# A change to a kernel

A Trainium2 kernel in raw Bass. Each change is traced through the code before it is run; then its result is given, and at the end why.

## The inputs

From the reference program:

~~~python
D_MODEL = 1024
BATCH = 1
SEQ = 1024
DEPTH = 2
N_MIXERS = 2
HEAD_DIM = 64
N_ATTN_HEADS = D_MODEL // (2 * HEAD_DIM)
ATTN_QK_DIM = 2 * N_ATTN_HEADS * HEAD_DIM
ATTN_V_DIM = N_ATTN_HEADS * 2 * HEAD_DIM
NA_HEADS = D_MODEL // HEAD_DIM
GRID_W = 64
NA_KH = 8
NA_KW = 16
D_FF = 2816
CONV_W = 3
Q_BLOCK = 128
LN_EPS = 1e-5
RMS_EPS = 1e-5
kernel_name = "hybrid_diffattn_natten_convffn_deepnorm"
_drawn_inputs = setup_inputs
def setup_inputs(seed: int = 0) -> dict:
    key = jax.random.key(seed)
    ks = jax.random.split(key, 20)
    n_a = (DEPTH + 1) // 2
    n_b = DEPTH // 2
    beta = (8.0 * DEPTH) ** -0.25
    sd = D_MODEL ** -0.5
    nrm = jax.random.normal
    x = nrm(ks[0], (BATCH, SEQ, D_MODEL), jnp.float32)
    attn_w_qk = nrm(ks[1], (n_a, D_MODEL, 2 * ATTN_QK_DIM), jnp.float32) * sd
    attn_w_v = nrm(ks[2], (n_a, D_MODEL, ATTN_V_DIM), jnp.float32) * (sd * beta)
    attn_w_qkv = jnp.concatenate([attn_w_qk, attn_w_v], axis=-1)
    attn_w_o = nrm(ks[3], (n_a, ATTN_V_DIM, D_MODEL), jnp.float32) * (ATTN_V_DIM ** -0.5 * beta)
    attn_lambda = nrm(ks[4], (n_a, 4, HEAD_DIM), jnp.float32) * 0.1
    attn_subln_g = 1.0 + 0.02 * nrm(ks[5], (n_a, 2 * HEAD_DIM), jnp.float32)
    na_dim = NA_HEADS * HEAD_DIM
    na_w_qk = nrm(ks[6], (n_b, D_MODEL, 2 * na_dim), jnp.float32) * sd
    na_w_v = nrm(ks[7], (n_b, D_MODEL, na_dim), jnp.float32) * (sd * beta)
    na_w_qkv = jnp.concatenate([na_w_qk, na_w_v], axis=-1)
    na_b_qkv = 0.01 * nrm(ks[8], (n_b, 3 * na_dim), jnp.float32)
    na_rpb = 0.05 * nrm(ks[9], (n_b, NA_HEADS, 2 * NA_KH - 1, 2 * NA_KW - 1), jnp.float32)
    na_w_o = nrm(ks[10], (n_b, na_dim, D_MODEL), jnp.float32) * (na_dim ** -0.5 * beta)
    na_b_o = 0.01 * nrm(ks[11], (n_b, D_MODEL), jnp.float32)
    ffn_w_in = nrm(ks[12], (DEPTH, D_MODEL, 2 * D_FF), jnp.float32) * (sd * beta)
    ffn_b_in = 0.01 * nrm(ks[13], (DEPTH, 2 * D_FF), jnp.float32)
    ffn_conv_w = nrm(ks[14], (DEPTH, CONV_W, 2 * D_FF), jnp.float32) * (CONV_W ** -0.5)
    ffn_conv_b = 0.01 * nrm(ks[15], (DEPTH, 2 * D_FF), jnp.float32)
    ffn_w_out = nrm(ks[16], (DEPTH, D_FF, D_MODEL), jnp.float32) * (D_FF ** -0.5 * beta)
    ffn_b_out = 0.01 * nrm(ks[17], (DEPTH, D_MODEL), jnp.float32)
    ln_g = 1.0 + 0.02 * nrm(ks[18], (DEPTH, 2, D_MODEL), jnp.float32)
    ln_b = 0.02 * nrm(ks[19], (DEPTH, 2, D_MODEL), jnp.float32)
    return {"x": x, "attn_w_qkv": attn_w_qkv, "attn_w_o": attn_w_o,
            "attn_lambda": attn_lambda, "attn_subln_g": attn_subln_g,
            "na_w_qkv": na_w_qkv, "na_b_qkv": na_b_qkv, "na_rpb": na_rpb,
            "na_w_o": na_w_o, "na_b_o": na_b_o,
            "ffn_w_in": ffn_w_in, "ffn_b_in": ffn_b_in, "ffn_conv_w": ffn_conv_w,
            "ffn_conv_b": ffn_conv_b, "ffn_w_out": ffn_w_out, "ffn_b_out": ffn_b_out,
            "ln_g": ln_g, "ln_b": ln_b}
def setup_inputs(seed=0):
    import zlib
    import numpy as np
    out = dict(_drawn_inputs(seed))
    spreads = {}
    factors = {'attn_lambda': 24.162,
     'attn_subln_g': 8.0,
     'na_b_qkv': 8.0,
     'na_rpb': 49.261,
     'na_b_o': 8.0,
     'ffn_b_in': 25.325,
     'ffn_conv_b': 26.348,
     'ffn_b_out': 5.55}
    for name, (base, spread) in spreads.items():
        noise = np.random.default_rng([zlib.crc32(name.encode()), seed]).standard_normal(out[name].shape)
        drawn = base * np.exp(spread * noise) if base else spread * noise
        out[name] = __import__('jax').numpy.asarray(drawn.astype(out[name].dtype))
    for name, factor in factors.items():
        out[name] = (out[name] * factor).astype(out[name].dtype)
    return out
~~~

## The kernel

This version passes the check below. Parts that the changes do not touch are left out, as marked.

~~~python
import math
from contextlib import ExitStack
import concourse.bass as bass
from concourse import mybir
F32 = mybir.dt.float32
F32R = mybir.dt.float32r
ALU = mybir.AluOpType
ACT = mybir.ActivationFunctionType
P = 128
BANK = 512
LEFT = 48
READY_HEADS = 2
# ... lines 13 to 15 left out
class Mem:
# ... lines 17 to 22 left out
    def sb(self, name, shape, dt=F32):
        return self.ctx.enter_context(self.nc.sbuf_tensor(f"{self.prefix}_{name}", shape, dt))
# ... lines 25 to 29 left out
    def ps(self, name, shape):
        return self.ctx.enter_context(self.nc.psum_tensor(f"{self.prefix}_{name}", shape, F32))
    def sem(self, name):
        self.sems.append(self.nc.alloc_semaphore(f"{self.prefix}_{name}"))
        return self.sems[-1]
def column_tile(w, start):
    return w.rearrange("(k p) n -> p k n", p=P)[:, :, bass.ds(start, P)]
class Prefetch:
    def __init__(self, m, wraw, tiles):
        self.wraw, self.tiles, self.done = wraw, tiles, m.sem("prefetched")
# ... lines 40 to 45 left out
    def wait(self, eng):
        eng.wait_ge(self.done, 16 * len(self.tiles))
class FirstHeads:
    def __init__(self, nc, m, raw, OT, XTh, XTl, tiles):
        self.nc, self.raw, self.OT, self.XTh, self.XTl, self.tiles = nc, raw, OT, XTh, XTl, tiles
# ... lines 51 to 61 left out
def diff_attention_stage(nc, x, w_qkv, lam_vec, subln_g, rpb, Z, OT, XTh, XTl, ident, S, lambda_init, shared_raw, next_tiles):
    D = w_qkv.shape[0]
    KT = D // P
# ... lines 65 to 80 left out
    with ExitStack() as ctx:
        m = Mem(nc, ctx, "da")
        wraw = shared_raw[:].rearrange("p s (k n) -> p s k n", k=KT)
        prefetch = Prefetch(m, shared_raw, next_tiles)
        wh = m.sb("wh", [P, 3, KT, P], F32R)
        wl = m.sb("wl", [P, 3, KT, P], F32R)
        raw = m.sb("raw", [P, 3, S])
# ... lines 88 to 129 left out
        w_high, w_low = m.sem("w_high"), m.sem("w_low")
# ... lines 131 to 154 left out
        def _(sp):
# ... lines 156 to 222 left out
        def _(pool):
# ... lines 224 to 297 left out
        def _(pe):
# ... lines 299 to 466 left out
        def _(act):
# ... lines 468 to 522 left out
            def ready_o(i, q):
                act.wait_ge(pv_done, i + 1)
                nc.scalar.activation(sq[:], pb[:, 0:QW], ACT.Square).then_inc(sq_ready, 1)
                nc.scalar.activation(og[:, q % 2], pb[:, 0:QW], ACT.Copy, scale=gsub[:, 1:2]).then_inc(og_ready, 1)
            def stacks(h, after):
# ... lines 528 to 530 left out
                for c in range(2):
                    a = slice(c * DH, (c + 1) * DH)
                    nc.scalar.activation(KH[a, c], raw[a, 1], ACT.Copy).then_inc(stack_high, 1)
                    nc.scalar.activation(QS[a, c], raw[a, 0], ACT.Copy).then_inc(stack_high, 1)
# ... lines 535 to 589 left out
        def _(dve):
            def x_low_part(t):
                dve.wait_ge(x_high, t + 1)
                at = (slice(None), slice(None), slice(t * P, (t + 1) * P))
                nc.vector.tensor_tensor(out=XTl[at], in0=xp[t], in1=XTh[at].bitcast(F32), op=ALU.subtract).then_inc(x_low, 1)
            def w_low_part(j):
                dve.wait_ge(w_high, j + 1)
                nc.vector.tensor_tensor(out=wl[:, j], in0=wraw[:, j % 2], in1=wh[:, j].bitcast(F32),
                                        op=ALU.subtract).then_inc(w_low, 1)
# ... lines 599 to 608 left out
            for i in range(2):
                nc.vector.tensor_tensor_reduce(out=lamp[:, i], in0=lamv[:, 2 * i * DH:(2 * i + 1) * DH],
                                               in1=lamv[:, (2 * i + 1) * DH:(2 * i + 2) * DH], scale=1.0, scalar=0.0,
                                               op0=ALU.mult, op1=ALU.add, accum_out=lams[:, i:i + 1]).then_inc(lam_dots, 1)
            nc.vector.tensor_scalar(gsub[:, 1:2], gsub[:, 0:1], 1.0 - lambda_init, None, ALU.mult).then_inc(g_ready, 1)
            def take_low(i, high, out):
                dve.wait_ge(t_high, i + 1)
                nc.vector.tensor_tensor(out=out, in0=tb[:], in1=high.bitcast(F32), op=ALU.subtract).then_inc(t_low, 1)
            def take_map(h, qt):
                at = (slice(None), (qt // 2) % 2, slice(None), slice((qt % 2) * P, (qt % 2 + 1) * P))
                take_low(t_index(h, qt), ATh[at], ATl[at])
            def combine(n, b):
                dve.wait_ge(scaled, n + 1)
                nc.vector.scalar_tensor_tensor(out=E[:, b, 0], in0=E[:, b, 0], scalar=rden[:, b, 0:1], in1=E[:, b, 1],
                                               op0=ALU.mult, op1=ALU.add).then_inc(combined, 1)
            def finish_o(h, q, out):
# ... lines 625 to 628 left out
                nc.vector.tensor_tensor(out=ostage[:, q % 2], in0=out[:, QW:2 * QW], in1=og[:, q % 2], op=ALU.mult).then_inc(o_ready, 1)
            def mean_square(i, out):
                dve.wait_ge(sum_done, i + 1)
                nc.vector.tensor_scalar(ms[:], out[:, QW:QW + 2], 1.0 / P, RMS_EPS, ALU.mult, ALU.add).then_inc(ms_ready, 1)
            def stacks(h):
                for c in range(2):
                    a, b = slice(c * DH, (c + 1) * DH), slice((1 - c) * DH, (2 - c) * DH)
                    dve.wait_ge(stack_high, 4 * h + 2 * c + 1)
                    nc.vector.tensor_tensor(out=KL[a, c], in0=raw[a, 1], in1=KH[a, c].bitcast(F32),
                                            op=ALU.subtract).then_inc(stack_low, 1)
                    dve.wait_ge(stack_high, 4 * h + 2 * c + 2)
                    nc.vector.tensor_tensor(out=QS[b, c], in0=raw[a, 0], in1=QS[a, c].bitcast(F32),
                                            op=ALU.subtract).then_inc(stack_low, 1)
# ... lines 642 to 654 left out
            def late_map(n):
                at = (slice(None), (n + QT) // 2 % 2, slice(None), slice((n % 2) * P, (n % 2 + 1) * P))
# ... lines 657 to 713 left out
            nc.vector.scalar_tensor_tensor(out=neglam[:], in0=lams[:, 3:4], scalar=-lambda_init, in1=lams[:, 2:3],
                                           op0=ALU.add, op1=ALU.subtract).then_inc(lam_ready, 1)
# ... lines 716 to 719 left out
class Norm:
    EPS = 1e-5
    def __init__(self, nc, m, X, g, b, XTh, XTl, ident, turned_psum, finished, gb=None):
        self.nc, self.X, self.g, self.b = nc, X, g, b
        self.XTh, self.XTl, self.ident, self.tp, self.finished = XTh, XTl, ident, turned_psum, finished
        TT, self.D = X.shape[1:]
        self.gb = m.sb("gb", [P, 2, self.D]) if gb is None else gb
        self.stats = m.sb("stats", [P, self.D // BANK, 6])
        self.mv = m.sb("mv", [P, TT, 2])
        self.ve = m.sb("ve", [P, TT])
        self.rstd = m.sb("rstd", [P, TT])
# ... lines 731 to 742 left out
        self.low_done = m.sem("low_done")
# ... lines 744 to 748 left out
    def load(self, sp):
        for i, v in enumerate((self.g, self.b)):
            sp.dma_start(self.gb[:, i], v.rearrange("(o d) -> o d", o=1).to_broadcast([P, self.D])).then_inc(self.gb_in, 16)
    def statistics(self, dve, t):
        nc = self.nc
        for i in range(self.D // BANK):
            nc.vector.bn_stats(self.stats[:, i], self.X[:, t, i * BANK:(i + 1) * BANK]).then_inc(self.stats_done, 1)
# ... lines 756 to 759 left out
    def gain(self, dve, t):
        if t == 0:
            dve.wait_ge(self.gb_in, 32)
        x = self.X[:, t]
        self.nc.vector.scalar_tensor_tensor(out=x, in0=x, scalar=self.mv[:, t, 0:1], in1=self.gb[:, 0], op0=ALU.subtract,
                                            op1=ALU.mult).then_inc(self.gained, 1)
    def finish(self, dve, t):
        dve.wait_ge(self.gained, t + 1)
        dve.wait_ge(self.rooted, t + 1)
        x = self.X[:, t]
        self.nc.vector.scalar_tensor_tensor(out=x, in0=x, scalar=self.rstd[:, t:t + 1], in1=self.gb[:, 1], op0=ALU.mult,
# ... lines 771 to 778 left out
    def scale(self, act, t):
        act.wait_ge(self.gained, t + 1)
        act.wait_ge(self.rooted, t + 1)
        self.nc.scalar.activation(self.X[:, t], self.X[:, t], ACT.Copy, scale=self.rstd[:, t:t + 1]).then_inc(self.scaled, 1)
    def shift(self, pool, t):
        pool.wait_ge(self.scaled, t + 1)
        self.nc.gpsimd.tensor_tensor(out=self.X[:, t], in0=self.X[:, t], in1=self.gb[:, 1], op=ALU.add).then_inc(self.shifted, 1)
    def turn(self, pe, t):
        self.wait_y(pe, t)
        if t >= 2:
            pe.wait_ge(self.low_done, t - 1)
        for k in range(self.D // P):
            last = self.nc.tensor.transpose(self.tp[t % 2][:, k], self.X[:, t, k * P:(k + 1) * P], self.ident[:])
        last.then_inc(self.turned, 1)
    def high(self, act, t):
        act.wait_ge(self.turned, t + 1)
        self.nc.scalar.activation(self.XTh[:, :, t * P:(t + 1) * P], self.tp[t % 2][:], ACT.Copy).then_inc(self.high_done, 1)
    def low(self, dve, t):
        dve.wait_ge(self.high_done, t + 1)
# ... lines 798 to 804 stand in the diff
        m = Mem(nc, ctx, name)
# ... lines 806 to 812 stand in the diff
        sums += [pg[t % 2][:] for t in range(FIRST, TT)]
        FINISHED = (TT - 2, TT - 1)
        norm = Norm(nc, m, X, g, b, XTh, XTl, ident, tp, FINISHED)
        w_in = [m.sem(f"w_in{i}") for i in range(2)]
        o_in = [m.sem(f"o_in{i}") for i in range(2)]
        x_in = [m.sem(f"x_in{t}") for t in range(TT)]
# ... lines 819 to 824 stand in the diff
        TURNS = {4: [0], 5: [1, 2], 6: [3, 4], 7: [5, 6, 7]}
        @block.sync
        def _(sp):
            def load_head(k):
                sp.dma_start(oraw[:, k % 2], OT[k * P:(k + 1) * P, :]).then_inc(o_in[k % 2], 16)
            for k in range(READY_HEADS, READY_HEADS + 2):
                load_head(k)
            for k in range(2, KT):
                if k == 2:
                    sp.wait_ge(first_low, 1)
                else:
                    sp.wait_ge(w_low, k - 2)
                sp.dma_start(raw[:, k % 2], w_o[k * P:(k + 1) * P, :]).then_inc(w_in[k % 2], 16)
# ... lines 838 to 840 left out
            for t in range(TT):
                sp.dma_start(X[:, t], x[t * P:(t + 1) * P, :]).then_inc(x_in[t], 16)
                if t == 0:
                    norm.load(sp)
            sp.wait_ge(w_low, KT - 1)
            prefetch.start(sp)
            prefetch.wait(sp)
        @block.gpsimd
        def _(pool):
            norm.set_power(pool)
            for k in range(1, KT):
                pool.wait_ge(w_high, k + 1)
                nc.gpsimd.tensor_tensor(out=wl[:, k], in0=raw[:, k % 2], in1=wh[:, k].bitcast(F32),
                                        op=ALU.subtract).then_inc(w_low, 1)
# ... lines 855 to 860 stand in the diff
                    biased(t)
            pool.wait_ge(norm.gb_in, 32)
            for t in range(TT):
                norm.root(pool, t)
                if b_o is not None and t == 0:
# ... lines 866 to 879 stand in the diff
                for n, (o, w) in enumerate(((XTh, wh), (XTh, wl), (XTl, wh))):
                    for half in range(D // BANK):
                        last = nc.tensor.matmul(sums[t][:, half * BANK:(half + 1) * BANK],
                                                o[:, k, t * P:(t + 1) * P], w[:, k, half * BANK:(half + 1) * BANK],
# ... lines 884 to 889 stand in the diff
                else:
                    pe.wait_ge(w_low, k)
                if k >= READY_HEADS:
                    pe.wait_ge(o_low, k - READY_HEADS + 1)
                for t in range(FIRST):
                    products(t, k)
            for t in range(FIRST, TT):
                pe.wait_ge(summed, t - FIRST + 1 if t < FIRST + 2 else t - 1)
                for k in range(KT):
                    products(t, k)
# ... lines 900 to 906 stand in the diff
                act.dma_start(bias[:], b_o.rearrange("(o d) -> o d", o=1).to_broadcast([P, D])).then_inc(bias_in, 16)
            for k in range(KT):
                if k >= 2:
                    act.wait_ge(w_in[k % 2], 16 * (k // 2))
                nc.scalar.activation(wh[:, k], raw[:, k % 2], ACT.Copy).then_inc(w_high, 1)
                if k < READY_HEADS:
                    continue
                act.wait_ge(o_in[k % 2], 16 * ((k - READY_HEADS) // 2 + 1))
                nc.scalar.activation(XTh[:, k], oraw[:, k % 2], ACT.Copy).then_inc(o_high, 1)
            for t in range(3):
                norm.scale(act, t)
            for t in range(FIRST, TT):
                for u in NORMS[t]:
# ... lines 920 to 925 stand in the diff
            dve.wait_ge(w_high, 1)
            nc.vector.tensor_tensor(out=wl[:, 0], in0=raw[:, 0], in1=wh[:, 0].bitcast(F32), op=ALU.subtract).then_inc(first_low, 1)
            for k in range(READY_HEADS, KT):
                dve.wait_ge(o_high, k - READY_HEADS + 1)
                nc.vector.tensor_tensor(out=XTl[:, k], in0=oraw[:, k % 2], in1=XTh[:, k].bitcast(F32),
                                        op=ALU.subtract).then_inc(o_low, 1)
            def add(t):
                dve.wait_ge(product, t + 1)
                dve.wait_ge(x_in[t], 16)
                nc.vector.scalar_tensor_tensor(out=X[:, t], in0=X[:, t], scalar=alpha, in1=sums[t], op0=ALU.mult,
                                               op1=ALU.add).then_inc(summed, 1)
            def normed(t):
                dve.wait_ge(summed, t + 1)
                if b_o is not None:
                    if t >= FIRST:
                        if t == FIRST:
                            dve.wait_ge(bias_in, 16)
                        nc.vector.tensor_tensor(out=X[:, t], in0=X[:, t], in1=bias[:], op=ALU.add).then_inc(with_bias, 1)
                    dve.wait_ge(with_bias, t + 1)
                norm.statistics(dve, t)
                norm.gain(dve, t)
                if t in FINISHED:
                    norm.finish(dve, t)
            for t in range(FIRST):
                add(t)
            for t in range(3):
                normed(t)
            add(4), normed(3), norm.low(dve, 0)
            add(5), normed(4), norm.low(dve, 1), norm.low(dve, 2), normed(5)
            add(6), normed(6), norm.low(dve, 3), norm.low(dve, 4)
            add(7), normed(7)
# ... lines 957 to 963 stand in the diff
    HK = KT // 2
    S = TT * P
    NT = 2 * FT
    PLAIN = 1
    NS = FT - PLAIN
    GROUPS = FT // 2 - 2
    OUTS = TT * (D // BANK)
    LAST = GROUPS * OUTS
    SLOTS = 4
# ... lines 973 to 975 left out
    with ExitStack() as ctx:
        m = Mem(nc, ctx, name)
        prefetch = None if last_layer else Prefetch(m, wraw, next_tiles)
        Rh = m.sb("Rh", [P, SLOTS, BANK], F32R)
        Rl, Rf = m.sb_two_names("Rl", [P, SLOTS, BANK])
        WDh, WDhf = m.sb_two_names("WDh", [P, 2, D])
        WDl, WDf = m.sb_two_names("WDl", [P, 2, D])
        H = m.sb("H", [P, 2, S + 2])
        C = m.sb("C", [P, 2, S])
        part = m.sb("part", [P, 2, BANK])
        par = m.sb("par", [P, 5, NT])
        centre = m.sb("centre", [P, 2, NT])
        delta = m.sb("delta", [P, 2, FT])
        plus = m.sb("plus", [P, P], F32R)
# ... lines 990 to 998 stand in the diff
        norm = Norm(nc, m, X, g, b, XTh, XTl, ident, ph, FINISHED, gain_rows)
        piece_in = [m.sem(f"piece_in{i}") for i in range(4)]
        quad_sum, quad_high, quad_low = m.sem("quad_sum"), m.sem("quad_high"), m.sem("quad_low")
        down_in = [m.sem(f"down_in{i}") for i in range(2)]
        down_high, down_low = m.sem("down_high"), m.sem("down_low")
        par_in, par_turned, par_set, pads_set, bias_in = (m.sem(s) for s in ("par_in", "par_turned", "par_set", "pads_set", "bias_in"))
        centre_step = m.sem("centre_step")
        plus_set, tokens_mixed, mixed, mix_high, mix_low = (
            m.sem(s) for s in ("plus_set", "tokens_mixed", "mixed", "mix_high", "mix_low"))
        up_done, up_out = m.sem("up_done"), m.sem("up_out")
# ... lines 1009 to 1015 left out
        block = ctx.enter_context(nc.Block())
        EARLY = 8
        POOL_BIAS = 6
        def a_slot(f):
            return (WH[:, 6 + f % 2], WL[:, 6 + f % 2]) if f < FT - 2 else (WH[:, f - FT + 4], WL[:, f - FT + 4])
        def d_slot(f):
            if f < FT - 2:
                return WDh[:, f % 2], WDl[:, f % 2], WDf[:, f % 2]
            return WH[:, f - FT + 2], WL[:, f - FT + 2], wraw[:, f - FT + 2]
        def block_of(x, k, t):
            return x[:, (k - 1) * HK:k * HK, (t - 1) * BANK:t * BANK]
# ... lines 1027 to 1030 left out
        def quad(gate, k):
            return wraw[:, gate, (k - 1) * BANK:k * BANK]
        quarter = {(k, t): (block_of(XTh, k, t), block_of(XTl, k, t)) for k in (1, 2) for t in (1, 2)}
        places = {B1: (kept_block(WH, 2), kept_block(WL, 2)), B3: (kept_block(WH, 4), kept_block(WL, 4)),
                  B4: (kept_block(WH, 0), kept_block(WL, 0)), B7: quarter[2, 1], B6: quarter[1, 2]}
        def four(x):
            return x.rearrange("p a (h n) -> p a h n", h=2)
        def tokens(k, t):
            return X[:, (t - 1) * 4:t * 4, (k - 1) * BANK:k * BANK].rearrange("p (a h) n -> p a h n", h=2)
        in_c, in_h, in_d = four(C[:]), four(H[:, :, 1:S + 1]), four(WDhf[:])
        token_mixes = {B1: (tokens(1, 1), tokens(2, 2), ALU.add, in_c), B3: (tokens(1, 2), tokens(2, 2), ALU.subtract, in_h),
                       B4: (tokens(2, 1), tokens(1, 1), ALU.subtract, in_c), B7: (tokens(2, 1), tokens(2, 2), ALU.add, in_d)}
# ... lines 1043 to 1047 left out
        def _(sp):
            sp.dma_start(prow[:, 0], b_in.rearrange("(t p) -> t p", p=P)).then_inc(par_in, 16)
            sp.dma_start(prow[:, 1:4], conv_w.rearrange("c (t p) -> t c p", p=P)).then_inc(par_in, 16)
            sp.dma_start(prow[:, 4], conv_b.rearrange("(t p) -> t p", p=P)).then_inc(par_in, 16)
# ... lines 1052 to 1066 left out
            def down(f):
                if f == 0:
                    sp.wait_ge(par_turned, 1)
                elif f == 1:
                    sp.wait_ge(biased, TT)
# ... lines 1072 to 1078 left out
            sp.dma_start(bias, b_out.rearrange("(o d) -> o d", o=1).to_broadcast([P, D])).then_inc(bias_in, 16)
# ... lines 1080 to 1090 left out
            norm.load(sp)
            if prefetch:
                sp.wait_ge(down_low, FT)
                prefetch.start(sp)
                prefetch.wait(sp)
            for t in range(TT):
                norm.wait_y(sp, t)
                sp.dma_start(x_out[t * P:(t + 1) * P, :], X[:, t]).then_inc(y_stored[t % 2], 16)
            for i in range(2):
                sp.wait_ge(y_stored[i], 16 * (TT // 2))
        @block.gpsimd
        def _(pool):
            nc.gpsimd.memset(H[:, :, 0:1], 0.0).then_inc(pads_set, 1)
            nc.gpsimd.memset(H[:, :, S + 1:S + 2], 0.0).then_inc(pads_set, 1)
            def add_bias(t):
# ... lines 1106 to 1108 left out
                nc.gpsimd.tensor_tensor(out=X[:, t], in0=X[:, t], in1=bias, op=ALU.add).then_inc(biased, 1)
            def quad_add(f, j):
                n, i = f - PLAIN, index(f, j)
                a, b, op = {M5: ((0, 1), (0, 2), ALU.add), M2: ((1, 1), (1, 2), ALU.add), M1: ((0, 1), (1, 2), ALU.add),
                            M7: ((0, 2), (1, 2), ALU.subtract), M6: ((1, 1), (0, 1), ALU.subtract)}[j]
# ... lines 1114 to 1118 left out
            def quad_lower(f, j):
# ... lines 1120 to 1122 left out
                nc.gpsimd.tensor_tensor(out=Rl[:, i % SLOTS], in0=src, in1=Rh[:, i % SLOTS].bitcast(F32),
                                        op=ALU.subtract).then_inc(quad_low, 1)
            def down_lower(f):
                pool.wait_ge(down_high, f + 1)
                high, low, full = d_slot(f)
                nc.gpsimd.tensor_tensor(out=low, in0=full, in1=high.bitcast(F32),
                                        op=ALU.subtract).then_inc(down_low, 1)
# ... lines 1130 to 1150 left out
                    next_quads(f + 1)
            for f in range(FT - 3, FT):
                down_lower(f)
            norm.set_power(pool)
            pool.wait_ge(norm.gb_in, 32)
            for t in range(TT):
                norm.root(pool, t)
                if t:
# ... lines 1159 to 1174 stand in the diff
                for half in range(2):
                    n = 2 * c + half
                    if n >= 2:
                        pe.wait_ge(mix_low, n - 1)
                    for k in range(2 * half, 2 * half + 2):
                        for t in range(4):
                            last = nc.tensor.transpose(po[:, k, t * P:(t + 1) * P], sums[:, t // 2, t % 2, k * P:(k + 1) * P],
                                                       ident[:])
                    last.then_inc(mixed, 1)
            def sum_mix(c):
                (ah, al), (bh, bl) = quarter[1, 2], quarter[1, 1]
                pe.wait_ge(plus_set, 1)
                for half in range(2):
                    n = 2 * c + half
                    pe.wait_ge(mix_low, n - 1)
                    for i in range(2 * half, 2 * half + 2):
                        for j, x in enumerate((ah, al, bh, bl)):
                            last = nc.tensor.matmul(po[:, i], plus[:], x[:, i], start=(j == 0), stop=(j == 3))
                    last.then_inc(mixed, 1)
            def multiply(f, j, out):
# ... lines 1195 to 1197 left out
                for k in range(HK):
                    wh, wl = (part[:, i % SLOTS, k * P:(k + 1) * P] for part in (Rh, Rl))
                    for n, (w, x) in enumerate(((wh, xh), (wh, xl), (wl, xh))):
# ... lines 1201 to 1238 left out
            def products(out, r, f0, n, first, last_f):
                t, half = r // 2, r % 2
                for f in range(f0, f0 + n):
                    (ah, al), (wh, wl, _) = a_slot(f), d_slot(f)
                    for j, (a, w) in enumerate(((ah, wh), (ah, wl), (al, wh))):
                        last = nc.tensor.matmul(out, a[:, t * P:(t + 1) * P], w[:, half * BANK:(half + 1) * BANK],
# ... lines 1245 to 1255 left out
            def down_four():
# ... lines 1257 to 1276 left out
                    products(last_bank(r), r, f0 + 3, 1, f0, FT - 1).then_inc(down_done, 1)
                for r in range(EARLY, OUTS):
                    pe.wait_ge(added, LAST + r - 3 if r >= EARLY + 4 else LAST + r - 7)
                    products(last_bank(r), r, f0, 4, f0, FT - 1).then_inc(down_done, 1)
                    if r % 2 and not last_layer:
                        u = r // 2 - 4
                        if u < 2:
                            pe.wait_ge(added, LAST + 2 * u + 6)
                        norm.turn(pe, u)
# ... lines 1286 to 1302 stand in the diff
                if f % 2 == 0 and f < FT - 2:
                    down(f // 2 - 1)
            down_four()
        @block.scalar
        def _(act):
            nc.scalar.preload_act_table(ACT.Gelu)
            def take(a):
                f, parity = a // 2, a % 2
                idx = f + parity * FT
                act.wait_ge(up_done, a + 1)
                if f:
                    act.wait_ge(conv_done, a - 1)
                nc.scalar.activation(H[:, parity, 1:S + 1], flat[parity], ACT.Identity, bias=par[:, 0, idx:idx + 1])
                if parity == 0 and f:
                    act.wait_ge(a_low, f)
                nc.scalar.activation(C[:, parity], flat[parity], ACT.Identity, bias=centre[:, 1, idx:idx + 1],
                                     scale=par[:, 2, idx:idx + 1]).then_inc(up_out, 1)
# ... lines 1320 to 1322 left out
            def high(f):
# ... lines 1324 to 1328 left out
                nc.scalar.activation(a_slot(f)[0], C[:, 0], ACT.Copy).then_inc(a_high, 1)
            def mix_copy(c):
                for half in range(2):
                    act.wait_ge(mixed, 2 * c + half + 1)
                    at = slice(2 * half, 2 * half + 2)
                    nc.scalar.activation(places[c][0][:, at], po[:, at], ACT.Copy).then_inc(mix_high, 1)
            def down_copy(f):
                act.wait_ge(down_in[f % 2], 16 * (f // 2 + 1))
                high_, _, full = d_slot(f)
                if f >= FT - 2:
                    act.wait_ge(made, index(FT - 1, M4) + 1)
                nc.scalar.activation(high_, full, ACT.Copy).then_inc(down_high, 1)
            def quad_copy(f, j):
# ... lines 1342 to 1351 left out
                nc.scalar.activation(Rh[:, i % SLOTS], src, ACT.Copy).then_inc(quad_high, 1)
            def keep(f, j):
                n = f - PLAIN
                act.wait_ge(made, index(f, j) + 1)
                if j == M5:
                    if n:
                        act.wait_ge(cross_h, 2 * n)
                    nc.scalar.activation(part[:, 0], P12, ACT.Copy).then_inc(kept, 1)
                else:
                    nc.scalar.activation(part[:, 1], P21, ACT.Copy).then_inc(kept, 1)
            def centre_tap(f, parity):
                n, idx = f - PLAIN, f + parity * FT
                act.wait_ge(a_low, f)
                act.wait_ge(cross_h, 2 * n + 1 + parity)
                act.wait_ge(main_h, 2 * n + 1 + parity)
                nc.scalar.activation(C[:, parity], H[:, parity, 1:S + 1], ACT.Identity, bias=par[:, 4, idx:idx + 1],
                                     scale=par[:, 2, idx:idx + 1]).then_inc(tapped, 1)
            nc.scalar.activation(plus[:], ident[:], ACT.Copy).then_inc(plus_set, 1)
# ... lines 1370 to 1376 stand in the diff
            mix_copy(B3)
            act.wait_ge(tokens_mixed, 4)
            for t in range(4):
                nc.scalar.activation(X[:, t], X[:, t], ACT.Copy, scale=alpha).then_inc(rescaled, 1)
            mix_copy(B4)
            act.wait_ge(par_set, 1)
            act.wait_ge(pads_set, 2)
            act.wait_ge(centre_step, 2)
            take(0)
            for t in range(4, TT):
                nc.scalar.activation(X[:, t], X[:, t], ACT.Copy, scale=alpha).then_inc(rescaled, 1)
# ... lines 1388 to 1427 left out
            for t in range(TT):
                if t >= 4 and not last_layer:
                    norm.high(act, t - 4)
                if t not in FINISHED:
                    norm.scale(act, t)
            if not last_layer:
                for t in range(TT - 4, TT):
                    norm.high(act, t)
        @block.vector
        def _(dve):
            def mix_lower(c):
                for half in range(2):
                    dve.wait_ge(mix_high, 2 * c + half + 1)
                    at = slice(2 * half, 2 * half + 2)
                    high, low = places[c]
                    nc.vector.tensor_tensor(out=low[:, at], in0=po[:, at], in1=high[:, at].bitcast(F32),
                                            op=ALU.subtract).then_inc(mix_low, 1)
            def add(r):
                t, half = r // 2 % TT, r % 2
                at = X[:, t, half * BANK:(half + 1) * BANK]
                dve.wait_ge(down_done, r + 1)
                nc.vector.tensor_tensor(out=at, in0=po[:, r % 4], in1=at, op=ALU.add).then_inc(added, 1)
            def left(f, parity):
# ... lines 1451 to 1455 left out
                nc.vector.scalar_tensor_tensor(out=C[:, parity], in0=H[:, parity, 0:S], scalar=par[:, 1, idx:idx + 1],
                                               in1=C[:, parity], op0=ALU.mult, op1=ALU.add).then_inc(conv_link, 1)
            def right(f, parity):
                a, idx = 2 * f + parity, f + parity * FT
                dve.wait_ge(conv_link, a + 1)
                nc.vector.scalar_tensor_tensor(out=C[:, parity], in0=H[:, parity, 2:S + 2], scalar=par[:, 3, idx:idx + 1],
                                               in1=C[:, parity], op0=ALU.mult, op1=ALU.add).then_inc(conv_done, 1)
            def product(f):
                dve.wait_ge(gated, f + 1)
                nc.vector.tensor_tensor(out=C[:, 0], in0=C[:, 0], in1=C[:, 1], op=ALU.mult).then_inc(prod_ready, 1)
            def low(f):
                dve.wait_ge(a_high, f + 1)
                high, out = a_slot(f)
                nc.vector.tensor_tensor(out=out, in0=C[:, 0], in1=high.bitcast(F32), op=ALU.subtract).then_inc(a_low, 1)
            def sum_u(f):
# ... lines 1471 to 1480 left out
                nc.vector.tensor_tensor(out=U, in0=P11, in1=part[:, 0], op=ALU.subtract).then_inc(u_first, 1)
                dve.wait_ge(kept, 2 * n + 2)
                dve.wait_ge(u_first, n + 1)
                nc.vector.tensor_tensor(out=U, in0=U, in1=part[:, 1], op=ALU.subtract).then_inc(u_done, 1)
# ... lines 1485 to 1506 left out
            def add_bias(t):
                dve.wait_ge(rescaled, t + 1)
                dve.wait_ge(bias_in, 16)
                nc.vector.tensor_tensor(out=X[:, t], in0=X[:, t], in1=bias, op=ALU.add).then_inc(biased, 1)
# ... lines 1511 to 1520 left out
            dve.wait_ge(par_set, 1)
            nc.vector.tensor_tensor(out=centre[:, 0], in0=par[:, 0], in1=par[:, 2], op=ALU.mult).then_inc(centre_step, 1)
            dve.wait_ge(centre_step, 1)
            nc.vector.tensor_tensor(out=centre[:, 1], in0=centre[:, 0], in1=par[:, 4], op=ALU.add).then_inc(centre_step, 1)
            for i in range(2):
                nc.vector.tensor_tensor(out=delta[:, i], in0=par[:, 0, i * FT:(i + 1) * FT],
                                        in1=par[:, 0, (1 - i) * FT:(2 - i) * FT], op=ALU.subtract).then_inc(centre_step, 1)
            mix_lower(B3)
            mix_lower(B4)
            for f in range(PLAIN, FT):
# ... lines 1531 to 1555 left out
                if f % 2 == 0 and f < FT - 2:
                    done = OUTS * (f // 2 - 1)
                    left(f, 0)
                    if f == 2:
                        dve.wait_ge(biased, TT)
# ... lines 1561 to 1574 left out
            def add_last(r):
                t, half = r // 2, r % 2
                at = X[:, t, half * BANK:(half + 1) * BANK]
                dve.wait_ge(down_done, LAST + r + 1)
                nc.vector.tensor_tensor(out=at, in0=last_bank(r), in1=at, op=ALU.add).then_inc(added, 1)
# ... lines 1580 to 1592 left out
def neighbourhood_stage(nc, w_qkv, b_qkv, Z, OT, XTh, XTl, ident, S, GW, KH_, KW, shared_raw, next_tiles):
    D = w_qkv.shape[0]
    KT = D // P
# ... lines 1596 to 1603 left out
    WIDE = KH_ * GW
    KB = WIDE // P
# ... lines 1606 to 1613 left out
    with ExitStack() as ctx:
        m = Mem(nc, ctx, "na")
        wraw = shared_raw[:].rearrange("p s (k n) -> p s k n", k=KT)
        prefetch = Prefetch(m, shared_raw, next_tiles)
        wh = m.sb("wh", [P, 3, KT, P], F32R)
        wl = m.sb("wl", [P, 3, KT, P], F32R)
        raw = m.sb("raw", [P, 3, S])
# ... lines 1621 to 1644 left out
        w_high, w_low = m.sem("w_high"), m.sem("w_low")
# ... lines 1646 to 1672 left out
        def _(sp):
# ... lines 1674 to 1721 left out
        def _(pool):
# ... lines 1723 to 1731 left out
            def table(h, c):
# ... lines 1733 to 1739 left out
                for r in range(2):
                    at = slice(r * GW, (r + 1) * GW)
# ... lines 1742 to 1763 left out
            def cross_v(h, s):
                pool.wait_ge(t_low, v_index(h, 1) + 1)
                pool.wait_ge(scaled, STEPS * h + s + 1)
                for r in range(2):
                    at, tile = slice(r * GW, (r + 1) * GW), KB * (1 - r)
# ... lines 1769 to 1814 left out
        def _(pe):
            def project(h, j, i0, n):
                if i0 == 0:
                    if j % 2 == 0:
                        pe.wait_ge(w_low, 3 * h + j // 2 + 1)
# ... lines 1820 to 1832 left out
            def score(h, s):
# ... lines 1834 to 1849 left out
                if wraps[qt]:
                    for r in range(2):
                        q = QZ[:, c, qt - WRAP0, r]
                        at = lo + r * WIDE
# ... lines 1854 to 1864 left out
            def turn_v(h, part):
# ... lines 1866 to 1869 left out
                for k in range(KB):
                    at = (part * KB + k) * P
                    last = nc.tensor.transpose(tb[i % 2][:, k, :], raw[:, 2, at:at + P], ident[:])
                last.then_inc(turned, 1)
            def weigh(h, s):
# ... lines 1875 to 1891 left out
                if wraps[qt]:
                    for r, v in enumerate((V[:, v0, c], Vx[:, qt - WRAP0, c])):
                        at = slice(r * GW, (r + 1) * GW)
# ... lines 1895 to 1899 left out
            nc.tensor.transpose(pb[1][:, 0:3 * H], brow[:], ident[0:3 * H, 0:3 * H]).then_inc(b_turned, 1)
# ... lines 1901 to 1926 left out
        def _(act):
            nc.scalar.preload_act_table(ACT.Exp)
            for j in range(3):
                if j == 2:
                    act.wait_ge(w_in[0], 16)
                nc.scalar.activation(wh[:, j], wraw[:, j % 2], ACT.Copy).then_inc(w_high, 1)
            act.wait_ge(b_turned, 1)
            nc.scalar.activation(bq[:].rearrange("p j h -> p (j h)"), pb[1][:, 0:3 * H], ACT.Copy).then_inc(b_set, 1)
            act.wait_ge(b_set, 1)
            nc.scalar.activation(bq[:, 0], bq[:, 0], ACT.Copy, scale=-(DH ** -0.5)).then_inc(b_scaled, 1)
# ... lines 1937 to 1942 left out
            def high(h, s):
# ... lines 1944 to 1947 left out
                nc.scalar.activation(PT[:, step % 3, :, 0], tb[i % 2][:], ACT.Copy).then_inc(t_high, 1)
            def high_v(h, part):
# ... lines 1950 to 1953 left out
                nc.scalar.activation(V[:, part * KB:(part + 1) * KB, :, 0],
                                     tb[i % 2][:].rearrange("p k (c d) -> p k c d", c=2), ACT.Copy).then_inc(t_high, 1)
            def take_o(h, s):
# ... lines 1957 to 1960 left out
                nc.scalar.activation(otmp[:], pb[pair % 2][DH:P, :], ACT.Copy).then_inc(o_half, 1)
            def stacks(h, c):
                a, _ = halves(c)
# ... lines 1964 to 1967 left out
                nc.scalar.activation(KH[a, c], raw[a, 1], ACT.Copy).then_inc(stack_high[c], 1)
                nc.scalar.activation(QS[a, c], raw[a, 0], ACT.Copy).then_inc(stack_high[c], 1)
# ... lines 1970 to 2011 left out
        def _(dve):
            def low(h, s):
                step, i = STEPS * h + s, t_index(h, s)
                dve.wait_ge(t_high, i + 1)
                nc.vector.tensor_tensor(out=PT[:, step % 3, :, 1], in0=tb[i % 2][:],
                                        in1=PT[:, step % 3, :, 0].bitcast(F32), op=ALU.subtract).then_inc(t_low, 1)
            def low_v(h, part):
                i, at = v_index(h, part), slice(part * KB, (part + 1) * KB)
                dve.wait_ge(t_high, i + 1)
                nc.vector.tensor_tensor(out=V[:, at, :, 1], in0=tb[i % 2][:].rearrange("p k (c d) -> p k c d", c=2),
                                        in1=V[:, at, :, 0].bitcast(F32), op=ALU.subtract).then_inc(t_low, 1)
            def add_o(h, s):
# ... lines 2024 to 2033 left out
                at = (s // 2 % 2) * 2 * P
                nc.vector.tensor_tensor(out=ostage[:, (s // 4) % 2, at:at + 2 * P].rearrange("p (t q) -> p t q", t=2),
                                        in0=osum[:, :, 0], in1=osum[:, :, 1], op=ALU.add).then_inc(o_ready, 1)
            def stacks(h, c):
                a, b = halves(c)
                dve.wait_ge(stack_high[c], 2 * h + 2)
                nc.vector.tensor_tensor(out=QS[b, c], in0=raw[a, 0], in1=QS[a, c].bitcast(F32),
                                        op=ALU.subtract).then_inc(stack_low[c], 1)
                nc.vector.tensor_tensor(out=KL[a, c], in0=raw[a, 1], in1=KH[a, c].bitcast(F32),
                                        op=ALU.subtract).then_inc(stack_low[c], 1)
                dve.wait_ge(stack_low[c], 2 * h + 2)
                nc.vector.tensor_copy(KL[b, c], KL[a, c].bitcast(F32)).then_inc(kl_dup[c], 1)
            for j in range(3):
                dve.wait_ge(w_high, j + 1)
                nc.vector.tensor_tensor(out=wl[:, j], in0=wraw[:, j % 2], in1=wh[:, j].bitcast(F32),
                                        op=ALU.subtract).then_inc(w_low, 1)
# ... lines 2050 to 2081 left out
def build(nc, x, attn_w_qkv, attn_w_o, attn_lambda, attn_subln_g, na_w_qkv, na_b_qkv, na_rpb, na_w_o, na_b_o,
          ffn_w_in, ffn_b_in, ffn_conv_w, ffn_conv_b, ffn_w_out, ffn_b_out, ln_g, ln_b, out):
    _, S, D = x.shape
    GW, KROWS, KCOLS = 64, 8, 16
    depth = ffn_w_in.shape[0]
    alpha = (2.0 * depth) ** 0.25
    lambda_init = 0.8 - 0.6
    x_dram, out_dram = x[0], out[0]
    OT = nc.dram_tensor("heads_t", [D, S], F32, kind="Internal").ap()
    x1 = nc.dram_tensor("x_mid", [S, D], F32, kind="Internal").ap()
    Z = nc.dram_tensor("rpb_rows", [na_rpb.shape[1], na_rpb.shape[2], GW * P], F32, kind="Internal").ap()
    with ExitStack() as ctx:
        XTh = ctx.enter_context(nc.sbuf_tensor("XTh", [P, D // P, S], F32R))
        XTl = ctx.enter_context(nc.sbuf_tensor("XTl", [P, D // P, S], F32R))
        raw = ctx.enter_context(nc.sbuf_tensor("raw_weights", [P, 2, D], F32))
        ident = ctx.enter_context(nc.sbuf_tensor("ident", [P, P], F32))
        first_rows = [[w[0][k * P:(k + 1) * P, :] for k in range(2)] for w in (attn_w_o, na_w_o)]
        first_up = [[column_tile(w, gate * ffn_w_out.shape[1]) for gate in range(2)] for w in (ffn_w_in[0], ffn_w_in[1])]
        first_qk = [column_tile(na_w_qkv[0], j * D) for j in range(2)]
        diff_attention_stage(nc, x_dram, attn_w_qkv[0], attn_lambda[0], attn_subln_g[0], na_rpb[0], Z, OT, XTh, XTl,
                             ident, S, lambda_init, raw, first_rows[0])
        for i in range(depth):
            if i == 1:
                neighbourhood_stage(nc, na_w_qkv[0], na_b_qkv[0], Z, OT, XTh, XTl, ident, S, GW, KROWS, KCOLS, raw,
                                    first_rows[1])
            with ExitStack() as layer:
                X = layer.enter_context(nc.sbuf_tensor(f"X{i}", [P, S // P, D], F32))
# ... lines 2109 to 2119 stand in the diff
    import numpy as np
    import concourse.bacc as bacc
    from concourse.bass_utils import run_bass_kernel_spmd
    nc = bacc.Bacc("TRN2", target_bir_lowering=False, num_devices=1, dynamic_dma_scratch_size=512)
    arrays, args = {}, []
    for name in _INS:
        a = np.ascontiguousarray(inputs[name])
        arrays[f"in_{name}"] = a
# ... lines 2128 to 2132 left out
~~~

## The check

Each version is built for the chip and then run in the instruction-level simulator with its race detector on. The run must end, and the outputs must be finite and agree with the reference within bounds. A version can fail by a data race, a semaphore race, a deadlock, NaN or inf, wrong values, a read of memory that it has not written, or a refusal by the build. The simulator fills memory that was never written with NaN and refuses most reads of bytes that still belong to an earlier tile.

## Change 1, to the kernel above

~~~diff
--- before.py
+++ after.py
@@ -798,7 +798,7 @@
         at = (slice(None), slice(None), slice(t * P, (t + 1) * P))
         self.nc.vector.tensor_tensor(out=self.XTl[at], in0=self.tp[t % 2][:], in1=self.XTh[at].bitcast(F32),
                                      op=ALU.subtract).then_inc(self.low_done, 1)
-def output_stage(nc, name, OT, w_o, b_o, x, g, b, X, XTh, XTl, ident, alpha, raw, wh, wl, next_tiles):
+def output_stage(nc, name, OT, w_o, b_o, x, g, b, X, XTh, XTl, ident, alpha, raw, wh, wl, next_tiles, acc):
     S, D = x.shape
     KT, TT = D // P, S // P
     with ExitStack() as ctx:
@@ -806,7 +806,8 @@
         prefetch = Prefetch(m, raw, next_tiles)
         oraw = m.sb("oraw", [P, 2, S])
         bias = m.sb("bias", [P, D])
-        pg = [m.ps(f"pg{i}", [P, D]) for i in range(2)]
+        up_high, up_low = m.sb("up_high", [P, 2, D], F32R), m.sb("up_low", [P, 2, D], F32R)
+        pg = acc
         tp = [m.ps(f"tp{i}", [P, KT, P]) for i in range(2)]
         FIRST = 4
         sums = [pg[0][:], pg[1][:], tp[0][:].rearrange("p k n -> p (k n)"), tp[1][:].rearrange("p k n -> p (k n)")]
@@ -819,6 +820,7 @@
         bias_in = m.sem("bias_in")
         first_low = m.sem("first_low")
         w_high, w_low, o_high, o_low = m.sem("w_high"), m.sem("w_low"), m.sem("o_high"), m.sem("o_low")
+        up_rounded, up_split, up_copied = m.sem("up_rounded"), m.sem("up_split"), m.sem("up_copied")
         product, summed, with_bias = (m.sem(s) for s in ("product", "summed", "with_bias"))
         block = ctx.enter_context(nc.Block())
         NORMS = {4: [3], 5: [4], 6: [5, 6], 7: [7]}
@@ -855,6 +857,13 @@
             def biased(t):
                 pool.wait_ge(summed, t + 1)
                 nc.gpsimd.tensor_tensor(out=X[:, t], in0=X[:, t], in1=bias[:], op=ALU.add).then_inc(with_bias, 1)
+            def split_up():
+                prefetch.wait(pool)
+                for k in range(2):
+                    nc.gpsimd.tensor_scalar(up_high[:, k], raw[:, k], 1.0, 1.0, ALU.mult, ALU.mult).then_inc(up_rounded, 1)
+                    pool.wait_ge(up_rounded, k + 1)
+                    nc.gpsimd.tensor_tensor(out=up_low[:, k], in0=raw[:, k], in1=up_high[:, k].bitcast(F32),
+                                            op=ALU.subtract).then_inc(up_split, 1)
             if b_o is not None:
                 pool.wait_ge(bias_in, 16)
                 for t in range(FIRST - 1):
@@ -866,14 +875,13 @@
                     biased(FIRST - 1)
                 if t not in FINISHED:
                     norm.shift(pool, t)
+                if t == TT - 2:
+                    split_up()
             pool.wait_ge(product, TT)
-            prefetch.wait(pool)
+            pool.wait_ge(up_split, 2)
             for k in range(2):
-                at = KT - 2 + k
-                nc.gpsimd.tensor_scalar(wh[:, at], raw[:, k], 1.0, 1.0, ALU.mult, ALU.mult).then_inc(w_high, 1)
-                pool.wait_ge(w_high, KT + k + 1)
-                nc.gpsimd.tensor_tensor(out=wl[:, at], in0=raw[:, k], in1=wh[:, at].bitcast(F32),
-                                        op=ALU.subtract).then_inc(w_low, 1)
+                nc.gpsimd.tensor_scalar(wl[:, KT - 2 + k], up_low[:, k].bitcast(F32), 1.0, 1.0, ALU.mult,
+                                        ALU.mult).then_inc(up_copied, 1)
         @block.tensor
         def _(pe):
             def products(t, k):
@@ -884,6 +892,13 @@
                                                 start=(k == 0 and n == 0), stop=(k == KT - 1 and n == 2))
                 if k == KT - 1:
                     last.then_inc(product, 1)
+            def up_half(a):
+                pe.wait_ge(up_split, a + 1)
+                pe.wait_ge(summed, TT - 1 + a)
+                for k in range(KT):
+                    for n, (w, x) in enumerate(((up_high, XTh), (up_high, XTl), (up_low, XTh))):
+                        nc.tensor.matmul(acc[a][:, 0:BANK], w[:, a, k * P:(k + 1) * P], x[:, k, 0:BANK],
+                                         start=(k == 0 and n == 0), stop=(k == KT - 1 and n == 2))
             for k in range(KT):
                 if k == 0:
                     pe.wait_ge(first_low, 1)
@@ -900,7 +915,11 @@
                 for u in TURNS[t]:
                     if u < 2:
                         pe.wait_ge(summed, u + 3)
+                    if u == TT - 1:
+                        pe.wait_ge(norm.low_done, TT // 2)
+                        up_half(0)
                     norm.turn(pe, u)
+            up_half(1)
         @block.scalar
         def _(act):
             if b_o is not None:
@@ -920,6 +939,11 @@
                     if u not in FINISHED:
                         norm.scale(act, u)
                 for u in TURNS[t]:
+                    if u == TT - 1:
+                        act.wait_ge(product, TT)
+                        act.wait_ge(up_rounded, 2)
+                        for k in range(2):
+                            nc.scalar.activation(wh[:, KT - 2 + k], up_high[:, k].bitcast(F32), ACT.Copy).then_inc(up_copied, 1)
                     norm.high(act, u)
         @block.vector
         def _(dve):
@@ -957,7 +981,7 @@
             for t in range(5, TT):
                 norm.low(dve, t)
 def ffn_stage(nc, name, w_in_d, b_in, conv_w, conv_b, w_out, b_out, g, b, x_out, X, XTh, XTl, ident, alpha, last_layer,
-              wraw, WH, WL, WHf, next_tiles):
+              wraw, WH, WL, WHf, next_tiles, acc):
     D = w_in_d.shape[0]
     FF = w_out.shape[0]
     KT, TT, FT = D // P, X.shape[1], FF // P
@@ -990,9 +1014,9 @@
         prow = WDf[0:NT, 0, 0:5 * P].rearrange("p (c n) -> p c n", c=5)
         bias = WDf[:, 1]
         gain_rows = WHf[:, 4:6]
-        ph = [m.ps(f"ph{i}", [P, KT, P]) for i in range(2)]
+        ph = [a[:].rearrange("p (k n) -> p k n", n=P) for a in acc]
         po = m.ps("po", [P, 4, BANK])
-        flat = [ph[i][:].rearrange("p k n -> p (k n)") for i in range(2)]
+        flat = [a[:] for a in acc]
         P11, P12, P21, P22 = (flat[i][:, h * BANK:(h + 1) * BANK] for i in range(2) for h in range(2))
         U = po[:, 3]
         FINISHED = (TT - 1,)
@@ -1159,16 +1183,15 @@
                     norm.shift(pool, t - 1)
         @block.tensor
         def _(pe):
-            def up_plain(a, half):
-                if a and half == 0:
+            def up_plain(a):
+                at = slice(BANK, 2 * BANK)
+                if a:
                     pe.wait_ge(par_set, 1)
-                at = slice(half * BANK, (half + 1) * BANK)
                 for k in range(KT):
                     for n, (w, x) in enumerate(((WH, XTh), (WH, XTl), (WL, XTh))):
                         last = nc.tensor.matmul(flat[a][:, at], w[:, 6 + a, k * P:(k + 1) * P], x[:, k, at],
                                                 start=(k == 0 and n == 0), stop=(k == KT - 1 and n == 2))
-                if half:
-                    last.then_inc(up_done, 1)
+                last.then_inc(up_done, 1)
             def turn_mix(c):
                 pe.wait_ge(tokens_mixed, c + 1)
                 sums = token_mixes[c][3]
@@ -1286,17 +1309,15 @@
                         if r == OUTS - 1:
                             for u in range(TT - 4, TT):
                                 norm.turn(pe, u)
-            up_plain(0, 0)
             pe.wait_ge(par_in, 48)
             for c in range(5):
-                last = nc.tensor.transpose(flat[1][:, c * NT:(c + 1) * NT], prow[:, c], ident[0:NT, 0:NT])
+                last = nc.tensor.transpose(flat[1][:, BANK + c * NT:BANK + (c + 1) * NT], prow[:, c], ident[0:NT, 0:NT])
             last.then_inc(par_turned, 1)
             turn_mix(B1)
-            up_plain(0, 1)
+            up_plain(0)
             turn_mix(B3)
-            up_plain(1, 0)
+            up_plain(1)
             turn_mix(B4)
-            up_plain(1, 1)
             turn_mix(B7)
             for f in range(PLAIN, FT):
                 up_seven(f)
@@ -1370,7 +1391,7 @@
             quad_copy(PLAIN, M5)
             quad_copy(PLAIN, M2)
             act.wait_ge(par_turned, 1)
-            nc.scalar.activation(par[:].rearrange("p c n -> p (c n)"), flat[1][:, 0:5 * NT], ACT.Copy).then_inc(par_set, 1)
+            nc.scalar.activation(par[:].rearrange("p c n -> p (c n)"), flat[1][:, BANK:BANK + 5 * NT], ACT.Copy).then_inc(par_set, 1)
             mix_copy(B1)
             quad_copy(PLAIN, M1)
             quad_copy(PLAIN, M3)
@@ -2109,11 +2130,12 @@
                 WH = layer.enter_context(nc.sbuf_tensor(f"WH{i}", [P, D // P, D], F32R))
                 WHf = nc.alloc_sbuf_tensor_at(f"WHf{i}", [P, D // P, D], F32, offset=nc.sbuf_base - 4 * D // P * D)
                 WL = layer.enter_context(nc.sbuf_tensor(f"WL{i}", [P, D // P, D], F32R))
+                acc = [layer.enter_context(nc.psum_tensor(f"acc{i}_{j}", [P, D], F32)) for j in range(2)]
                 output_stage(nc, f"wo{i}", OT, (attn_w_o, na_w_o)[i][0], (None, na_b_o[0])[i], (x_dram, x1)[i],
-                             ln_g[i, 0], ln_b[i, 0], X, XTh, XTl, ident, alpha, raw, WH, WL, first_up[i])
+                             ln_g[i, 0], ln_b[i, 0], X, XTh, XTl, ident, alpha, raw, WH, WL, first_up[i], acc)
                 ffn_stage(nc, f"ff{i}", ffn_w_in[i], ffn_b_in[i], ffn_conv_w[i], ffn_conv_b[i], ffn_w_out[i], ffn_b_out[i],
                           ln_g[i, 1], ln_b[i, 1], (x1, out_dram)[i], X, XTh, XTl, ident, alpha, i == depth - 1, raw, WH,
-                          WL, WHf, first_qk)
+                          WL, WHf, first_qk, acc)
 _INS = ["x", "attn_w_qkv", "attn_w_o", "attn_lambda", "attn_subln_g", "na_w_qkv", "na_b_qkv", "na_rpb", "na_w_o",
         "na_b_o", "ffn_w_in", "ffn_b_in", "ffn_conv_w", "ffn_conv_b", "ffn_w_out", "ffn_b_out", "ln_g", "ln_b"]
 def kernel(**inputs):
~~~

### Trace

1. Hunks in order.
 - `output_stage` gains `acc`; `pg = acc` replaces its own two PSUM tensors. New SBUF `up_high`, `up_low` [P, 2, 1024] F32R.
 - New semaphores `up_rounded`, `up_split`, `up_copied`.
 - Pool gets `split_up`, called at t == 6; its tail now writes only `wl[:, 6:8]`, from `up_low`.
 - PE gets `up_half(a)`: writes `acc[a][:, 0:512]`. `up_half(0)` sits before `turn(7)`, `up_half(1)` at the end.
 - Act copies `up_high` into `wh[:, 6:8]` before `high(7)`.
 - `ffn_stage` takes `acc`; `ph` and `flat` become views. `up_plain(a)` does only columns 512..1023. The parameter transposes, and Act's read of them, move to columns 512..731 of `flat[1]`.
 - `build` allocates `acc` per layer, after `WL`.

2. Space. PSUM: `acc` is 2 × 4 KiB = 4 banks; with `tp` (4 banks) that is 8, and with `po` (4 banks) also 8. SBUF in `output_stage`: XTh, XTl, X, WH, WL are 5 × 32768 = 163840; raw 8192; ident 512; oraw 8192; bias 4096; gb 8192; the new pair 16384; stats, mv, ve, rstd 48 + 64 + 32 + 32 = 176. The total is 209584 bytes. The Trainium skill's SBUF page gives 224 KiB active, with 16 KiB of scratch usually taken off, leaving about 208 KiB. That already fits, and here `dynamic_dma_scratch_size=512` is passed. A few lines of Norm are left out. `WHf` is placed from `nc.sbuf_base` before `acc` is allocated, and `acc` is in PSUM, so its offset is unmoved.

3. Is `raw` loaded before Pool reads it? SP does `sp.wait_ge(w_low, KT - 1)`, which is 7, then `prefetch.start(sp)`. Pool's loop k = 1..7 gives exactly 7 increments of `w_low`. `split_up` begins with `prefetch.wait(pool)`, a wait for 32. SP needs nothing from late PE work there. For k = 0: `up_high[:, 0]` written, `up_rounded` 1, wait 1, `up_low[:, 0]` written, `up_split` 1. For k = 1 both reach 2. The wait between the two Pool operations is present. All operands are SBUF, legal for Pool, and F32R outputs are read back through `.bitcast(F32)`.

4. `up_half(0)`: which data and bank? It writes acc[0] columns 0..511. The sums are pg0, pg1, tp0, tp1 for t = 0..3, then pg0, pg1, pg0, pg1 for t = 4..7. So `pg[0]` is last read by `add(6)`. `pe.wait_ge(summed, TT - 1 + a)` is 7 for a = 0, and summed rises once per `add` in order on DVE, so 7 means `add(6)` finished. While `add(7)` reads acc[1] (banks of the other tensor), PE writes acc[0]: different banks. For a = 1 the wait is 8, after `add(7)`. Both close.

5. Inputs of `up_half`: `x[:, k, 0:BANK]` is tokens 0..511, that is t = 0..3 of XTh and XTl. PE waits `norm.low_done` ≥ 4, and `low(t)` waits `high_done` t + 1, so both parts of four tiles are final. DVE runs low(0), low(1), low(2), low(3) in this order. Act's later `high(4..7)` writes columns from 512 up. Weights: `up_split` a + 1 covers `up_low[:, a]`, and since Pool waited on `up_rounded` before it, `up_high[:, a]` too. Each group starts at k = 0, n = 0 and stops at k = 7, n = 2, alone in its bank.

6. Could the new waits form a cycle? PE at u = 7 needs low_done 4, up_split 1 and summed 7. `low(3)` comes after `add(6), normed(6)`. `normed(6)` runs `finish(6)`, which needs rooted 7, Pool's `root(6)`; that precedes `split_up`. Pool reaches t = 6 after `shift(5)`, which needs scaled 6; Act does `scale(5)` under NORMS[6], before any t = 7 wait. `high(3)`, `high(4)` are in TURNS[6], before Act's new waits.

7. Continue: `finish(7)` needs rooted 8, and Pool's `root(7)` follows `split_up`, which needs only the DMA. Act at u = 7 waits product 8, incremented in `products(7, 7)`, before PE's turns, and up_rounded 2. `high(5)` and `high(6)` come before that wait, so low(5) proceeds and `turn(7)`'s low_done ≥ 6 is reached. `add(7)` needs product 8, already issued, so `up_half(1)`'s summed 8 arrives. No cycle.

8. Are WH slots 6 and 7 overwritten too early? Act waits product 8, and the last matmul of `products(7, 7)` carries it. The Trainium skill's TensorE page says matmuls complete in program order, so every read of `wh` and `wl` is past. Pool's `wl` writes keep `pool.wait_ge(product, TT)`, plus `up_split` 2. Act reads `up_high` while PE reads it: two reads. Rounding already rounded values again should change nothing, so the copies agree with what the old code stored. `up_copied` has increments from Act and Pool but no wait, so no wait can be met ambiguously.

9. Crossing the stage end: `up_half(1)` carries no increment, and `up_high` is freed there. Does something order it against the next stage? `nc.Block()` closes before `ffn_stage`. The unchanged `up_plain` opens without a wait on XTl, whose last `norm.low(dve, 7)` increment nobody awaits, nor did the old Pool `w_low` tail have a waiter. So the block end must order completed work of the engines. For PE specifically the printed lines do not show its mechanism; that is the residual risk. The accumulator reads have further cover: `take(0)` waits `up_done` 1, a later PE matmul.

10. FFN banks. Transposes now go to flat[1] columns 512 + 0..219 (NT = 44, 5 × 44 = 220): bank 3 of the pair, while `up_half(1)`'s kept result is in bank 2. The PSUM page says a clearing start affects only its own 2 KiB bank, so banks 0 and 2 keep data. Act reads the matching `BANK:BANK + 5 * NT` after `par_turned`. `up_plain(1)` overwrites bank 3 and waits `par_set` first; `up_plain(0)` writes bank 1, disjoint from Act's read.

11. `up_done` counts: 1 after `up_plain(0)`, 2 after `up_plain(1)`, as before. `take(0)` reads all of flat[0]: columns 0..511 from `up_half(0)`, 512..1023 from `up_plain(0)`. Nothing printed writes bank 0 or 2 between: `turn_mix` targets `po`, and `up_seven` follows the four mixes on PE.

12. Does a mix overwrite what `up_plain` reads? B1, B3, B4 go to slots 2.., 4.., 0.. of WH and WL; B7 goes to `quarter[2, 1]`, tokens 0..511, which `up_plain` no longer reads; B6 is later. `up_plain(1)` now ends before `turn_mix(B4)`, earlier than before. Its par_set wait depends on Act's par copy, reached before `mix_copy(B1)`, needing only `par_turned`, which PE issues first. That order is acyclic. Norm indexes `ph` views as `[t % 2][:, k]` and `[:]`, which the rearranged [P, 8, 128] shape supports.

13. Weighing: no fault found. The riskiest new access is `up_half(0)` writing acc[0] while the final norms run, closed by `pe.wait_ge(summed, TT - 1 + a)` and low_done 4; the next is the unsignalled last PE group across the block end. The forecast is a pass.

Verdict before the run: it passes the check (chance of passing: 86 in 100).

### Result

The version passed the check. It also gave the right result on a Trainium2 chip.

## Why change 1 passed

A near version failed with a data race:

~~~text
RaceCondition: Single-core race (core 0)
READ(wo0_up_low) without proper synchronization with prior op WRITE(wo0_up_low) which is Pool instruction #263, but this READ is only synchronized with Pool instructions through #262.
Prior Instruction I-3251 :  PL TensorTensor wait:S[wo0_up_rounded]>=2 out=[dt.float32r@wo0_up_low_set+1024:[[2048, 128], [1, 1024]]] in=[dt.float32@raw_weights_set+1024:[[2048, 128], [1, 1024]], dt.float32@wo0_up_high_set+1024:[[2048, 128], [1, 1024]]] op=AluOpType.subtract  update:S[wo0_up_split]++1
[cut]
~~~

From that version to this one:

~~~diff
--- before.py
+++ after.py
@@ -879,4 +879,5 @@
                     split_up()
             pool.wait_ge(product, TT)
+            pool.wait_ge(up_split, 2)
             for k in range(2):
                 nc.gpsimd.tensor_scalar(wl[:, KT - 2 + k], up_low[:, k].bitcast(F32), 1.0, 1.0, ALU.mult,
~~~

The easiest place to break is Pool's last copy. In `split_up` the second trip writes `up_low[:, 1]` with a `tensor_tensor` whose only signal is `up_split`. Pool later reads `up_low[:, k]` itself, to fill `wl[:, KT - 2 + k]`. Its other waits do not cover that write: `pool.wait_ge(up_rounded, k + 1)` reaches only the `tensor_scalar` before it, and `pool.wait_ge(product, TT)` follows PE matmuls that never depend on `up_split`. `pool.wait_ge(up_split, 2)` closes it.

The near version lacked exactly that line. Its message names the write: Pool #263, a subtract into `wo0_up_low_set+1024` (the k = 1 half), waiting on `wo0_up_rounded` ≥ 2. The read was synchronized only through #262, likely that `tensor_scalar`. The reader's instruction is cut; it is likely Pool's k = 1 copy, since PE already waits `pe.wait_ge(up_split, a + 1)`.

The deciding rule comes from the message: a Pool read of what an earlier Pool instruction wrote needs a wait that covers that write, or an explicit drain, and a wait that reaches only the instruction before it is not enough. The GPSIMD page says that consecutive Pool instructions are no barrier between cores, but its hazard is a read of partitions that a different core wrote. Here every operand spans the same 128 partitions, so the page does not itself cover this pair. The near version on a chip: not run.

The trace in hindsight. The closest step is 8, which lists "plus `up_split` 2", but only as a guard of the `wl` writes; it never asks who orders Pool's read of `up_low[:, 1]` after Pool's own write. Step 3 checks the same kind of pair for `up_high` only, and step 13 ranks `up_half(0)` as riskiest.

Step 9 is false in "the unchanged `up_plain`": the diff rewrites it to do only columns 512..1023 and puts the parameter transposes ahead of it on PE.

The counts in steps 2, 4, 7 and 10 recount correctly. Step 9's block end, step 12's slots and B6 order, and its "needing only `par_turned`" (two `quad_copy` calls precede the copy on Act) rest on code that is not printed. The pass shows no race or deadlock from them in the simulator, and the right chip result supports this there.

To carry over. When a change makes Pool read back a buffer that Pool wrote earlier, find the last write of that buffer and check that a wait or an explicit drain ahead of the read covers it; a wait met by the instruction just before that write does not cover it.
